# A change to a kernel

A Trainium2 kernel in raw Bass. Each change is traced through the code before it is run; then its result is given, and at the end why.

## The inputs

From the reference program:

~~~python
D_MODEL = 1024
BATCH = 1
SEQ = 512
DEPTH = 2
CHUNK = 64
EPS = 1e-6
D_RNN = 1536
RNN_BLOCKS = 16
BLOCK_W = D_RNN // RNN_BLOCKS
CONV_WIDTH = 4
LRU_C = 8.0
HEAD_DIM = 64
N_Q_HEADS = D_MODEL // HEAD_DIM
N_KV_HEADS = 2
GROUP = N_Q_HEADS // N_KV_HEADS
WINDOW = 128
WINDOW_CHUNKS = WINDOW // CHUNK
KEYS_PER_BLOCK = WINDOW_CHUNKS * CHUNK
NEG_INF = -1e30
D_FF = ((8 * D_MODEL // 3 + 255) // 256) * 256
kernel_name = "yoco_rglru_swa_sink_alibi_sandwich"
_drawn_inputs = setup_inputs
def setup_inputs(seed: int = 0) -> dict:
    key = jax.random.key(seed)
    ks = jax.random.split(key, 24)
    n_a = DEPTH // 2
    n_b = DEPTH - n_a
    f32 = jnp.float32
    nrm = lambda k, shape, fan: jax.random.normal(k, shape, f32) * fan ** -0.5
    gain = lambda k, shape: 1.0 + 0.05 * jax.random.normal(k, shape, f32)
    a0 = jax.random.uniform(ks[9], (n_a, D_RNN), f32, 0.9, 0.999)
    sig = a0 ** (1.0 / LRU_C)
    return {
        "x": jax.random.normal(ks[0], (BATCH, SEQ, D_MODEL), f32),
        "a_w_in": nrm(ks[1], (n_a, D_MODEL, 2 * D_RNN), D_MODEL),
        "a_conv_w": nrm(ks[2], (n_a, CONV_WIDTH, D_RNN), CONV_WIDTH),
        "a_conv_b": 0.01 * jax.random.normal(ks[3], (n_a, D_RNN), f32),
        "a_w_rg": nrm(ks[4], (n_a, RNN_BLOCKS, BLOCK_W, BLOCK_W), BLOCK_W),
        "a_b_rg": 0.01 * jax.random.normal(ks[5], (n_a, RNN_BLOCKS, BLOCK_W), f32),
        "a_w_ig": nrm(ks[6], (n_a, RNN_BLOCKS, BLOCK_W, BLOCK_W), BLOCK_W),
        "a_b_ig": 0.01 * jax.random.normal(ks[7], (n_a, RNN_BLOCKS, BLOCK_W), f32),
        "a_lam": jnp.log(sig / (1.0 - sig)),
        "a_w_out": nrm(ks[8], (n_a, D_RNN, D_MODEL), D_RNN),
        "kv_norm": gain(ks[10], (D_MODEL,)),
        "w_kv": nrm(ks[11], (D_MODEL, 2 * N_KV_HEADS * HEAD_DIM), D_MODEL),
        "b_w_q": nrm(ks[12], (n_b, D_MODEL, N_Q_HEADS * HEAD_DIM), D_MODEL),
        "b_sinks": jax.random.normal(ks[13], (n_b, N_Q_HEADS), f32),
        "b_w_o": nrm(ks[14], (n_b, N_Q_HEADS * HEAD_DIM, D_MODEL), N_Q_HEADS * HEAD_DIM),
        "ffn_w_gu": nrm(ks[15], (DEPTH, D_MODEL, 2 * D_FF), D_MODEL),
        "ffn_w_down": nrm(ks[16], (DEPTH, D_FF, D_MODEL), D_FF),
        "mix_pre": gain(ks[17], (DEPTH, D_MODEL)),
        "mix_post": gain(ks[18], (DEPTH, D_MODEL)),
        "ffn_pre": gain(ks[19], (DEPTH, D_MODEL)),
        "ffn_post": gain(ks[20], (DEPTH, D_MODEL)),
    }
def setup_inputs(seed=0):
    import zlib
    import numpy as np
    out = dict(_drawn_inputs(seed))
    spreads = {}
    factors = {'a_b_rg': 23.658, 'a_b_ig': 8.0}
    for name, (base, spread) in spreads.items():
        noise = np.random.default_rng([zlib.crc32(name.encode()), seed]).standard_normal(out[name].shape)
        drawn = base * np.exp(spread * noise) if base else spread * noise
        out[name] = __import__('jax').numpy.asarray(drawn.astype(out[name].dtype))
    for name, factor in factors.items():
        out[name] = (out[name] * factor).astype(out[name].dtype)
    return out
~~~

## The kernel

This version passes the check below. Parts that the changes do not touch are left out, as marked.

~~~python
import concourse.bass as bass
from concourse import mybir
from contextlib import ExitStack
F32 = mybir.dt.float32
F32R = mybir.dt.float32r
BF16 = mybir.dt.bfloat16
I32 = mybir.dt.int32
ALU = mybir.AluOpType
ACT = mybir.ActivationFunctionType
AX = mybir.AxisListType
P = 128
D, S, R, FF = 1024, 512, 1536, 2816
DC, RC, FC = D // P, R // P, FF // P
TC = S // P
BW = 96
HD, HEADS, CHUNK = 64, 16, 64
EPS = 1e-6
MASKED = 1e33
W_COLS = 1024
T_IN = 0
T_OUT = T_IN + 32
T_GU = [T_OUT + RC, 0]
T_DN = [T_GU[0] + 2 * FC, 0]
T_KV = T_DN[0] + FC
T_K, T_V = T_KV, T_KV + 2
T_Q = T_KV + 2
Q_TILE = [T_KV + 1, T_KV + 3] + [T_Q + m for m in range(2, DC)]
T_O = T_Q + DC
T_GU[1] = T_O + DC
T_DN[1] = T_GU[1] + 2 * FC
T_END = T_DN[1] + FC
LAST_K = 4
RI_AT = [0, 256, 640 - 128]
RI_COLS = 896
R_TILE, I_TILE = 6, 7
R_CONV_W, R_CONV_B, R_BRG, R_BIG, R_LAM, R_KV, R_Q, R_ROWS = 0, 48, 60, 72, 84, 96, 104, 112
START_PARTS = [(0, 0, 4), (0, 4, 8), (1, 0, 4), (1, 4, 8), (2, 0, 8), (3, 0, 8)]
PAIRS_H = HEADS // 2
WIN = 3 * CHUNK
Q_BANK = [1, 3] + [2] * 6
def is_gate_tile(t):
    return t < T_OUT and t % 8 >= R_TILE
def raw_before(t):
    t -= 4
    while t >= 0 and is_gate_tile(t):
        t -= 4
    return t
def dmas_of(t):
    return 2 if T_KV <= t < T_GU[1] and t not in (T_K, T_V) else 1
def raw_count(t):
    n = 0
    while t >= 0:
        n += 16 * dmas_of(t)
        t = raw_before(t)
    return n
def scaled_index(t):
    return t - T_KV
class Count:
    def __init__(self, sem):
        self.sem, self.n = sem, 0
    def inc(self, ins):
        ins.then_inc(self.sem, 1)
        self.n += 1
        return self.n
def trunk(nc, x, a_w_in, a_conv_w, a_conv_b, a_w_rg, a_b_rg, a_w_ig, a_b_ig, a_lam, a_w_out,
# ... lines 66 to 68 left out
    def sb(name, shape, dt=F32, offset=None):
        n = 2 if dt == BF16 else 4
        for d in shape[1:]:
            n *= d
        if offset is None:
            offset = at["top"]
            at["top"] += (n + 31) // 32 * 32
        at[name] = offset
        return nc.alloc_sbuf_tensor_at(name, shape, dt, offset=offset)
# ... lines 78 to 105 left out
    U = at["top"]
# ... lines 107 to 134 left out
    v_diag = sb("v_diag", [P, 2 * TC, 2, CHUNK])
    v_hi = sb("v_hi", [P, 2 * TC, P], F32R)
# ... lines 137 to 156 left out
    with ExitStack() as ctx:
        ps = ctx.enter_context(nc.psum_tensor("ps", [P, 8, S], F32))
        def bank(b):
            return ps[:, b, :]
        def acc(t):
            return ps[:, 2 * t:2 * t + 2, :].rearrange("p b n -> p (b n)")
        def turned_in(t):
            return ps[:, 2 * t:2 * t + 2, :].rearrange("p b (k n) -> p (b k) n", n=P)
        def turned_v(half):
            return bank(half).rearrange("p (c n) -> p c n", n=P)
        def sem(name):
            return ctx.enter_context(nc.semaphore(name))
# ... lines 169 to 189 left out
        tiles_done = sem("tiles_done")
# ... lines 191 to 229 left out
        vdiag_ready = sem("vdiag_ready")
        khi_ready = sem("khi_ready")
        v_turned = sem("v_turned")
        vhi_ready = sem("vhi_ready")
# ... lines 234 to 238 left out
        s_read = sem("s_read")
# ... lines 240 to 250 left out
        def post_at(b, t):
            return TC + 2 * TC * b + (t if b == 3 else 2 * t)
        def pre_at(b, t):
            return t if b < 0 else TC + 2 * TC * b + 2 * t + 1
        block = ctx.enter_context(nc.Block())
        @block.sync
        def _(sp):
            def raw_free(t):
                if raw_before(t) >= 0:
                    sp.wait_ge(w_lo_ready, raw_before(t) + 1)
            def chunks(t, src):
                raw_free(t)
                dst = raw[:, t % 4, :].rearrange("p (k n) -> p k n", n=P)
                sp.dma_start(dst, src).then_inc(raw_landed[t % 4], 16)
            def rows(t, src):
                raw_free(t)
                sp.dma_start(raw[:, t % 4, :], src).then_inc(raw_landed[t % 4], 16)
            def load_in(t):
                g, p = t // 8, t % 8
                half, m = (1, 3 * g + p) if p < 3 else (0, 3 * g + p - 3)
                chunks(t, win_v[:, :, half, m, :])
            def load_gates(t):
                g, which = t // 8, t % 8 - R_TILE
                if g == 0:
                    sp.wait_ge(zero_ready, 1)
                else:
                    sp.wait_ge(w_lo_ready, t - 8 + 1)
                for b, r0, n, k, p0 in ri_parts:
                    lo = RI_AT[k] + BW * b
                    sp.dma_start(ri_raw[p0:p0 + n, which, lo:lo + BW], rg_v[which][r0:r0 + n, b, g, :])\
                        .then_inc(ri_landed[which], 16)
            def load_gains(b):
                if b == 0:
                    sp.wait_ge(w_lo_ready, T_OUT)
                else:
                    sp.wait_ge(h_ready, TC * b)
                sp.dma_start(gpost[:, :], gain_post[b].broadcast_to([P, D])).then_inc(post_landed, 16)
                if b == 0 or b == 2:
                    if b == 2:
                        sp.wait_ge(hn_ready, TC)
                    sp.dma_start(gpre[:, :], gain_pre[b].broadcast_to([P, D])).then_inc(pre_landed, 16)
            def load_x(c):
                sp.dma_start(h[:, c, :], x[0, c * P:(c + 1) * P, :]).then_inc(x_landed[c], 16)
# ... lines 294 to 317 left out
            def load_ffn(f):
                for p in range(2 * FC):
                    chunks(T_GU[f] + p, gu_v[f][:, :, p % 2, p // 2, :])
                    if p == 10:
                        load_gains(2 * f + 1)
                for k in range(FC):
                    rows(T_DN[f] + k, dn_v[f][k])
            load_ffn(0)
            def load_queries(m):
                t = Q_TILE[m]
                raw_free(t)
                for g in range(2):
                    dst = raw[:, t % 4, :].rearrange("p (k n) -> p k n", n=P)[:, :, HD * g:HD * g + HD]
                    sp.dma_start(dst, q_v[:, :, g, m, :]).then_inc(raw_landed[t % 4], 16)
# ... lines 332 to 336 left out
            for m in range(DC):
                t = T_O + m
                raw_free(t)
                for g in range(2):
                    sp.dma_start(raw[HD * g:HD * g + HD, t % 4, :], o_v[g, m, :, :]).then_inc(raw_landed[t % 4], 16)
                if m == 0:
                    load_gains(2)
# ... lines 344 to 353 left out
        def _(pool):
            steps = Count(pool_steps)
            def then(ins):
                pool.wait_ge(pool_steps, steps.inc(ins))
# ... lines 358 to 368 left out
            nc.gpsimd.tensor_tensor(w_lo[:, 0, :], raw[:, 0, :], w_hi[:, 0, :].bitcast(F32), ALU.subtract)\
                .then_inc(w_lo_ready, 1)
            def scale_rows(t):
                pool.wait_ge(raw_landed[t % 4], raw_count(t))
                col = R_KV if t in (T_K, T_V) else R_Q
                tile = raw[:, t % 4, :].rearrange("p (k n) -> p k n", n=P)
                gains = rnn[:, col:col + DC].rearrange("p (k o) -> p k o", o=1).broadcast_to([P, DC, P])
                nc.gpsimd.tensor_tensor(tile, tile, gains, ALU.mult).then_inc(raw_scaled, 1)
# ... lines 377 to 380 left out
            nc.gpsimd.memset(k_hi[:, 0:CHUNK].bitcast(F32), 0.0)
            nc.gpsimd.memset(k_lo[:, 0:CHUNK].bitcast(F32), 0.0).then_inc(kpad_ready, 1)
        @block.scalar
        def _(act):
            def split_hi(t):
                if t >= T_END:
                    return
                if is_gate_tile(t):
                    which = t % 8 - R_TILE
                    act.wait_ge(ri_landed[which], 96 * (t // 8 + 1))
                elif T_KV <= t < T_O:
                    act.wait_ge(raw_scaled, scaled_index(t) + 1)
                else:
                    act.wait_ge(raw_landed[t % 4], raw_count(t))
                if t >= 4:
                    act.wait_ge(tiles_done, t - 3)
                if is_gate_tile(t):
                    nc.scalar.copy(w_hi[:, t % 4, 0:RI_COLS], ri_raw[:, t % 8 - R_TILE, :]).then_inc(w_hi_ready, 1)
                else:
                    nc.scalar.copy(w_hi[:, t % 4, :], raw[:, t % 4, :]).then_inc(w_hi_ready, 1)
            def root_mean_square(n, src):
                nc.scalar.activation(junk[:, :], src, ACT.Square, scale=D ** -0.5, accum_out=ss[:, n:n + 1])\
                    .then_inc(sq_ready, 1)
                act.wait_ge(sq_ready, n + 1)
                nc.scalar.activation(std[:, n:n + 1], ss[:, n:n + 1], ACT.Sqrt, bias=eps[:, 0:1]).then_inc(std_ready, 1)
            def x_high(b, t):
                act.wait_ge(turned, TC * b + t + 1)
                nc.scalar.copy(x_hi[:, :, t * P:(t + 1) * P], turned_in(t)).then_inc(xhi_ready, 1)
            act.wait_ge(eps_ready, 1)
            nc.scalar.activation(std[:, 32:33], eps[:, 0:1], ACT.Sqrt)
            def square_x(t):
                act.wait_ge(x_landed[t], 16)
                if t == 0:
                    act.wait_ge(ident_ready, 1)
                root_mean_square(pre_at(-1, t), h[:, t, :])
            def first_high(i):
                t, k0, k1 = START_PARTS[i]
                act.wait_ge(first_turned, i + 1)
                nc.scalar.copy(x_hi[:, k0:k1, t * P:(t + 1) * P], turned_in(t)[:, k0:k1, :]).then_inc(first_hi, 1)
            square_x(0)
            square_x(1)
# ... lines 422 to 432 left out
            def tanh_i(g):
                for j in range(3):
                    c = 3 * g + j
                    act.wait_ge(tiles_done, 8 * g + I_TILE + 1)
                    if g > 0:
                        act.wait_ge(ylo_ready, c - 2)
                    nc.scalar.activation(t_i[:, j, :], bank((12 * g + 9 + j) % 8), ACT.Tanh,
                                         bias=half_b[:, RC + c:RC + c + 1], scale=0.5).then_inc(ti_ready, 1)
            def tanh_r(g):
                for j in range(3):
                    c = 3 * g + j
                    if c == 0:
                        act.wait_ge(params_ready, 1)
                    act.wait_ge(tiles_done, 8 * g + R_TILE + 1)
                    if g > 0:
                        act.wait_ge(state_ready, c - 2)
                    nc.scalar.activation(t_u[:, j, :], bank((12 * g + 6 + j) % 8), ACT.Tanh,
                                         bias=half_b[:, c:c + 1], scale=0.5).then_inc(tr_ready, 1)
            def exp_tanh(g):
                act.wait_ge(tr_ready, 3 * g + 3)
                for j in range(3):
                    c = 3 * g + j
                    nc.scalar.activation(e_u[:, j, :], t_u[:, j, :], ACT.Exp, bias=sp4[:, c:c + 1], scale=sp4[:, c:c + 1])
                    nc.scalar.activation(t_u[:, j, :], t_u[:, j, :], ACT.Tanh, bias=sp2[:, c:c + 1],
                                         scale=sp2[:, c:c + 1]).then_inc(te_ready, 1)
            def roots(g):
                act.wait_ge(te_ready, 3 * g + 3)
                for j in range(3):
                    nc.scalar.activation(root[j], t_u[:, j, :], ACT.Sqrt, scale=0.25).then_inc(roots_ready, 1)
            def xc_high(g, j):
                act.wait_ge(conv_ready, 3 * g + j + 1)
                nc.scalar.copy(xc_hi[:, j, :], xc[:, j, :]).then_inc(xchi_ready, 1)
            def gelu(g, j):
                c = 3 * g + j
                act.wait_ge(tiles_done, 8 * g + 3 + j + 1)
                if c >= 4:
                    act.wait_ge(y_ready, c - 3)
                nc.scalar.activation(gate[:, c % 4, :], bank((12 * g + 3 + j) % 8), ACT.Gelu_apprx_tanh)\
                    .then_inc(gelu_ready, 1)
            def y_high(g, j):
                c = 3 * g + j
                act.wait_ge(y_ready, c + 1)
                nc.scalar.copy(y_hi[:, c, :], t_i[:, j, :]).then_inc(yhi_ready, 1)
            for g in range(5):
                t = 8 * g
# ... lines 478 to 510 left out
            def post(b, t):
                act.wait_ge(acc_ready, TC * b + t + 1)
                root_mean_square(post_at(b, t), acc(t))
            def pre(b, t):
                act.wait_ge(h_ready, TC * b + t + 1)
                root_mean_square(pre_at(b, t), h[:, t, :])
            def boundary(b):
# ... lines 518 to 526 left out
                x_high(b, 1)
                split_hi(n + 2)
                pre(b, 2)
                split_hi(n + 3)
                post(b, 3)
                x_high(b, 2)
                pre(b, 3)
                split_hi(n + 4)
                x_high(b, 3)
            boundary(0)
            def ffn(f):
                def silu(n):
                    act.wait_ge(tiles_done, T_GU[f] + 2 * n + 1)
                    nc.scalar.activation(hid_f[:, n, 1, :], bank(2 * n % 8), ACT.Silu).then_inc(silu_ready, 1)
                def hid_high(n):
                    act.wait_ge(hid_ready, FC * f + n + 1)
                    nc.scalar.copy(hid[:, n, 0, :], hid_f[:, n, 1, :]).then_inc(hidhi_ready, 1)
                for p in range(1, 2 * FC):
                    split_hi(T_GU[f] + p + 3)
                    if p % 2:
                        silu(p // 2)
                    else:
                        hid_high(p // 2 - 1)
                for k in range(FC - LAST_K):
                    split_hi(T_DN[f] + k + 3)
                    if k == 0:
                        hid_high(FC - 1)
            ffn(0)
            boundary(1)
            act.wait_ge(tiles_done, T_KV + 1)
            act.wait_ge(kpad_ready, 1)
            nc.scalar.mul(k_hi[:, CHUNK:], bank(0), HD ** -0.5).then_inc(khi_ready, 1)
            split_hi(T_Q + 2)
            def q_high(m):
                act.wait_ge(tiles_done, Q_TILE[m] + 1)
                if m >= 2:
                    act.wait_ge(s_ready, 2 * (m - 2) + 2)
                nc.scalar.copy(q_hi[:, m % 2, :], bank(Q_BANK[m])).then_inc(qhi_ready, 1)
            q_high(0)
            q_high(1)
            def v_high():
                for half in range(2):
                    act.wait_ge(v_turned, half + 1)
                    nc.scalar.copy(v_hi[:, 4 * half:4 * half + 4, :], turned_v(half)).then_inc(vhi_ready, 1)
            def exponentials(m, js):
                if js[0] == 0:
                    act.wait_ge(max_ready, m + 1)
                for j in js:
                    for g in range(2):
                        n = 2 * j + g
                        nc.scalar.activation(s_sb[:, m % 2, j, :, g, :], s_sb[:, m % 2, j, :, g, :], ACT.Exp,
                                             bias=sm[:, m % 2, 1, n:n + 1], accum_out=sm[:, m % 2, 3, n:n + 1])
                if js[-1] == TC - 1:
                    nc.scalar.activation(sm[:, m % 2, 4, :], sm[:, m % 2, 2, :], ACT.Exp).then_inc(p_exp, 1)
            def divided(m):
                act.wait_ge(den_ready, m + 1)
                for j in range(TC):
                    n = 2 * j + 1
                    ins = nc.scalar.mul(s_sb[:, m % 2, j, :, 1, :], s_sb[:, m % 2, j, :, 1, :], sm[:, m % 2, 5, n:n + 1])
                ins.then_inc(p1_ready, 1)
            def p_high(m, odd):
                act.wait_ge(pt_ready, 2 * m + odd + 1)
                n = 4 * P - odd * CHUNK
                nc.scalar.copy(p_hi[:, odd, :, :].rearrange("p c n -> p (c n)")[:, 0:n], ps[:, odd, 0:n])\
                    .then_inc(phi_ready, 1)
            def o_high(m):
                act.wait_ge(o_ready, m + 1)
                nc.scalar.copy(o_hi[:, m, :], bank(3)).then_inc(ohi_ready, 1)
            for m in range(-1, PAIRS_H):
                if m >= 1:
                    o_high(m - 1)
                if m >= 0:
                    divided(m)
                if m >= 0 and T_Q + m + 5 < T_O + 4:
                    split_hi(T_Q + m + 5)
                if m >= 0:
                    p_high(m, 0)
                    p_high(m, 1)
                if m + 1 < PAIRS_H:
                    exponentials(m + 1, [0, 1])
                if 0 <= m < PAIRS_H - 2:
                    q_high(m + 2)
                if m + 1 < PAIRS_H:
                    exponentials(m + 1, [2, 3])
                if m == -1:
                    v_high()
                    split_hi(T_Q + 3)
                    split_hi(T_Q + 4)
            o_high(PAIRS_H - 1)
            for t in range(T_O + 4, T_O + DC - 1):
                split_hi(t)
            boundary(2)
            ffn(1)
            split_hi(T_END - 1)
            for t in range(TC - 1):
                post(3, t)
            for half in range(2):
                act.wait_ge(last_acc, half + 1)
                nc.scalar.activation(junk[:, 0:S], bank(2 * TC - 2 + half), ACT.Square, scale=D ** -0.5,
                                     accum_out=last_ss[:, half:half + 1]).then_inc(last_sq, 1)
                act.wait_ge(last_sq, half + 1)
                if half == 0:
                    nc.scalar.activation(last_ss[:, 2:3], last_ss[:, 0:1], ACT.Identity, bias=eps[:, 0:1])\
                        .then_inc(last_sum, 1)
            act.wait_ge(last_sum, 1)
            n = post_at(3, TC - 1)
            nc.scalar.activation(std[:, n:n + 1], last_ss[:, 1:2], ACT.Sqrt, bias=last_ss[:, 2:3]).then_inc(std_ready, 1)
        @block.vector
        def _(dve):
            v = nc.vector
            steps = Count(dve_steps)
            def then(ins):
                dve.wait_ge(dve_steps, steps.inc(ins))
            def split_lo(t):
                if t >= T_END:
                    return
                dve.wait_ge(w_hi_ready, t + 1)
                if t == 1:
                    dve.wait_ge(w_lo_ready, 1)
                if is_gate_tile(t):
                    v.tensor_tensor(w_lo[:, t % 4, 0:RI_COLS], ri_raw[:, t % 8 - R_TILE, :],
                                    w_hi[:, t % 4, 0:RI_COLS].bitcast(F32), ALU.subtract).then_inc(w_lo_ready, 1)
                else:
                    v.tensor_tensor(w_lo[:, t % 4, :], raw[:, t % 4, :], w_hi[:, t % 4, :].bitcast(F32), ALU.subtract)\
                        .then_inc(w_lo_ready, 1)
            def reciprocal(n):
                dve.wait_ge(std_ready, n + 1)
                then(v.reciprocal(rstd[:, n:n + 1], std[:, n:n + 1]))
                return rstd[:, n:n + 1]
            def x_low(b, t):
                dve.wait_ge(xhi_ready, TC * b + t + 1)
                cols = slice(t * P, (t + 1) * P)
                v.tensor_tensor(x_lo[:, :, cols], turned_in(t), x_hi[:, :, cols].bitcast(F32), ALU.subtract)\
                    .then_inc(xlo_ready, 1)
            def normalise_x(i):
                t, k0, k1 = START_PARTS[i]
                n = pre_at(-1, t)
                r = reciprocal(n) if k0 == 0 else rstd[:, n:n + 1]
                if i == 0:
                    dve.wait_ge(gain_spread, 1)
                if t >= 2:
                    dve.wait_ge(first_turned, 2 * t - 2)
                cols = slice(k0 * P, k1 * P)
                v.scalar_tensor_tensor(out=work[:, t % 2, cols], in0=h[:, t, cols], scalar=r, in1=acc(3)[:, cols],
                                       op0=ALU.mult, op1=ALU.mult).then_inc(first_hn, 1)
            def first_low(i):
                t, k0, k1 = START_PARTS[i]
                dve.wait_ge(first_hi, i + 1)
                tok = slice(t * P, (t + 1) * P)
                v.tensor_tensor(x_lo[:, k0:k1, tok], turned_in(t)[:, k0:k1, :], x_hi[:, k0:k1, tok].bitcast(F32),
                                ALU.subtract).then_inc(first_lo, 1)
# ... lines 678 to 687 left out
            dve.wait_ge(rows_ready, 1)
            v.tensor_copy(rnn[:, :], ps[:, 3, 0:R_ROWS]).then_inc(rnn_ready, 1)
            dve.wait_ge(rnn_ready, 1)
            lam = rnn[:, R_LAM:R_LAM + RC]
# ... lines 692 to 695 left out
            def parameters():
# ... lines 697 to 721 left out
                then(v.tensor_copy(dist[:, 2, :], dist[:, 1, :]))
                v.memset(dist[:, 0, 0:CHUNK], MASKED).then_inc(params_ready, 1)
            def with_gate(g):
                for j in range(3):
                    dve.wait_ge(ti_ready, 3 * g + j + 1)
                    v.scalar_tensor_tensor(out=t_i[:, j, :], in0=t_i[:, j, :], scalar=1.0, in1=xc[:, j, :],
                                           op0=ALU.add, op1=ALU.mult).then_inc(gated_xc, 1)
            def recurrence(g, j):
                c = 3 * g + j
                dve.wait_ge(roots_ready, c + 1)
                v.scalar_tensor_tensor(out=t_u[:, j, :], in0=e_u[:, j, :], scalar=1.0, in1=t_u[:, j, :],
                                       op0=ALU.add, op1=ALU.mult)
                then(v.scalar_tensor_tensor(out=root[j], in0=e_u[:, j, :], scalar=1.0, in1=root[j],
                                            op0=ALU.add, op1=ALU.mult))
                v.tensor_scalar(t_u[:, j, :], t_u[:, j, :], -1.0, 1.0, ALU.mult, ALU.add)
                then(v.tensor_tensor(root[j], root[j], t_i[:, j, :], ALU.mult))
                v.tensor_tensor_scan(t_i[:, j, :], t_u[:, j, :], root[j], 0.0, ALU.mult, ALU.add)\
                    .then_inc(state_ready, 1)
            def gated_state(g, j):
                c = 3 * g + j
                dve.wait_ge(gelu_ready, c + 1)
                dve.wait_ge(state_ready, c + 1)
                v.tensor_tensor(t_i[:, j, :], t_i[:, j, :], gate[:, c % 4, :], ALU.mult).then_inc(y_ready, 1)
            def y_low(g, j):
                c = 3 * g + j
                dve.wait_ge(yhi_ready, c + 1)
                v.tensor_tensor(y_lo[:, c, :], t_i[:, j, :], y_hi[:, c, :].bitcast(F32), ALU.subtract)\
                    .then_inc(ylo_ready, 1)
            def conv(g, j):
                c = 3 * g + j
                src = bank((12 * g + j) % 8)
                dve.wait_ge(tiles_done, 8 * g + j + 1)
                if g > 0:
                    dve.wait_ge(gated_xc, c - 2)
# ... lines 756 to 766 left out
            def xc_low(g, j):
                dve.wait_ge(xchi_ready, 3 * g + j + 1)
                v.tensor_tensor(xc_lo[:, j, :], xc[:, j, :], xc_hi[:, j, :].bitcast(F32), ALU.subtract)\
                    .then_inc(xclo_ready, 1)
# ... lines 771 to 808 left out
            def after_post(b, t):
                r = reciprocal(post_at(b, t))
                if t == 0:
                    dve.wait_ge(post_landed, 16 * (b + 1))
                then(v.scalar_tensor_tensor(out=work[:, 0, :], in0=acc(t), scalar=r, in1=gpost[:, :], op0=ALU.mult,
                                            op1=ALU.mult))
                v.tensor_tensor(h[:, t, :], h[:, t, :], work[:, 0, :], ALU.add).then_inc(h_ready, 1)
            def after_pre(b, t):
                r = reciprocal(pre_at(b, t))
                if t > 0:
                    dve.wait_ge(turned, TC * b + t)
                if b == 1:
                    v.tensor_scalar(work[:, 1, :], h[:, t, :], r, None, ALU.mult).then_inc(hn_ready, 1)
                    return
                if t == 0:
                    dve.wait_ge(pre_landed, 16 * (b // 2 + 1))
                v.scalar_tensor_tensor(out=work[:, 1, :], in0=h[:, t, :], scalar=r, in1=gpre[:, :], op0=ALU.mult,
                                       op1=ALU.mult).then_inc(hn_ready, 1)
            def boundary(b):
# ... lines 828 to 840 left out
                x_low(b, 2)
                split_lo(n + 3)
                after_pre(b, 3)
                split_lo(n + 4)
                x_low(b, 3)
            boundary(0)
            def ffn(f):
                def gated(n):
                    dve.wait_ge(tiles_done, T_GU[f] + 2 * n + 2)
                    dve.wait_ge(silu_ready, FC * f + n + 1)
                    v.tensor_tensor(hid_f[:, n, 1, :], hid_f[:, n, 1, :], bank(2 * n % 8 + 1), ALU.mult)\
                        .then_inc(hid_ready, 1)
                def hid_low(n):
                    dve.wait_ge(hidhi_ready, FC * f + n + 1)
                    v.tensor_tensor(hid[:, n, 1, :], hid_f[:, n, 1, :], hid[:, n, 0, :].bitcast(F32), ALU.subtract)\
                        .then_inc(hidlo_ready, 1)
                for p in range(1, 2 * FC):
                    split_lo(T_GU[f] + p + 3)
                    if p % 2 == 0:
                        gated(p // 2 - 1)
                    elif p >= 3:
                        hid_low(p // 2 - 1)
                for k in range(FC - LAST_K):
                    split_lo(T_DN[f] + k + 3)
                    if k == 0:
                        gated(FC - 1)
                    if k == 1:
                        hid_low(FC - 1)
            ffn(0)
            boundary(1)
            def scale_rows(t):
                dve.wait_ge(raw_landed[t % 4], raw_count(t))
                tile = raw[:, t % 4, :].rearrange("p (k n) -> p k n", n=P)
                gains = rnn[:, R_Q:R_Q + DC].rearrange("p (k o) -> p k o", o=1).broadcast_to([P, DC, P])
                v.tensor_tensor(tile, tile, gains, ALU.mult).then_inc(raw_scaled, 1)
            dve.wait_ge(raw_scaled, 4)
            scale_rows(T_Q + 2)
            dve.wait_ge(khi_ready, 1)
            v.scalar_tensor_tensor(out=k_lo[:, CHUNK:], in0=bank(0), scalar=HD ** -0.5, in1=k_hi[:, CHUNK:].bitcast(F32),
                                   op0=ALU.mult, op1=ALU.subtract).then_inc(klo_ready, 1)
            def q_low(m):
                dve.wait_ge(qhi_ready, m + 1)
                v.tensor_tensor(q_lo[:, m % 2, :], bank(Q_BANK[m]), q_hi[:, m % 2, :].bitcast(F32), ALU.subtract)\
                    .then_inc(qlo_ready, 1)
            scale_rows(T_Q + 3)
            q_low(0)
            def biased(m, pair):
                dve.wait_ge(s_ready, 2 * m + pair + 1)
                js = slice(2 * pair, 2 * pair + 2)
                for g in range(2):
                    head = m + PAIRS_H * g
                    src = ps[:, 4 + 2 * pair + g, 0:2 * WIN].rearrange("p (c w) -> p c w", w=CHUNK)
                    into = s_sb[:, m % 2, js, :, :, :].rearrange("p j c g w -> p (j c) g w")[:, :, g, :]
                    away = dist[:, pair:pair + 2, :].rearrange("p j (c w) -> p (j c) w", w=CHUNK)
                    ins = v.scalar_tensor_tensor(out=into, in0=away, scalar=slopes[:, head:head + 1], in1=src,
                                                 op0=ALU.mult, op1=ALU.add)
                ins.then_inc(s_read, 1)
            def row_max(m):
                b = m % 2
                dve.wait_ge(s_read, 2 * (m + 1))
                then(v.tensor_reduce(sm[:, b, 0, :].rearrange("p (j g) -> p j g", g=2),
                                     s_sb[:, b, :, :, :, :].rearrange("p j c g w -> p j g c w"), AX.XY, ALU.max))
                sink = sinks[:, m, :, :].rearrange("p j g -> p (j g)")
                then(v.tensor_tensor(sm[:, b, 0, :], sm[:, b, 0, :], sink, ALU.max))
                v.tensor_scalar(sm[:, b, 1, :], sm[:, b, 0, :], -1.0, None, ALU.mult)
                v.tensor_tensor(sm[:, b, 2, :], sink, sm[:, b, 0, :], ALU.subtract).then_inc(max_ready, 1)
            def divided(m):
                b = m % 2
                dve.wait_ge(p_exp, m + 1)
                then(v.tensor_tensor(sm[:, b, 5, :], sm[:, b, 3, :], sm[:, b, 4, :], ALU.add))
                v.reciprocal(sm[:, b, 5, :], sm[:, b, 5, :]).then_inc(den_ready, 1)
                dve.wait_ge(den_ready, m + 1)
                for j in range(TC):
                    ins = v.tensor_scalar(s_sb[:, b, j, :, 0, :], s_sb[:, b, j, :, 0, :], sm[:, b, 5, 2 * j:2 * j + 1], None,
                                          ALU.mult)
                ins.then_inc(p0_ready, 1)
            def p_low(m, odd):
                dve.wait_ge(phi_ready, 2 * m + odd + 1)
                n = 4 * P - odd * CHUNK
                v.tensor_tensor(p_lo[:, odd, :, :].rearrange("p c n -> p (c n)")[:, 0:n], ps[:, odd, 0:n],
                                p_hi[:, odd, :, :].rearrange("p c n -> p (c n)")[:, 0:n].bitcast(F32), ALU.subtract)\
                    .then_inc(plo_ready, 1)
            def o_low(m):
                dve.wait_ge(ohi_ready, m + 1)
                v.tensor_tensor(o_lo[:, m, :], bank(3), o_hi[:, m, :].bitcast(F32), ALU.subtract).then_inc(olo_ready, 1)
            biased(0, 0)
            biased(0, 1)
            row_max(0)
            dve.wait_ge(tiles_done, T_V + 1)
            for g in range(2):
                head = slice(HD * g, HD * g + HD)
                ins = v.tensor_copy(v_diag[head, :, g, :], ps[head, 2, :].rearrange("p (c n) -> p c n", n=CHUNK))
            ins.then_inc(vdiag_ready, 1)
            split_lo(T_Q + 2)
            q_low(1)
            for half in range(2):
                dve.wait_ge(vhi_ready, half + 1)
                v.tensor_tensor(v_lo[:, 4 * half:4 * half + 4, :], turned_v(half),
                                v_hi[:, 4 * half:4 * half + 4, :].bitcast(F32), ALU.subtract).then_inc(v_ready, 1)
            split_lo(T_Q + 3)
            scale_rows(T_Q + 4)
            scale_rows(T_Q + 5)
            split_lo(T_Q + 4)
            for m in range(PAIRS_H):
                divided(m)
                if m >= 1:
                    o_low(m - 1)
                if m + 1 < PAIRS_H:
                    biased(m + 1, 0)
                    biased(m + 1, 1)
                    if m + 2 < PAIRS_H:
                        row_max(m + 1)
                if m + 2 == PAIRS_H:
                    split_lo(T_O + 3)
                p_low(m, 0)
                p_low(m, 1)
                if m + 2 == PAIRS_H:
                    row_max(m + 1)
                if m + 2 < PAIRS_H:
                    q_low(m + 2)
                    split_lo(T_Q + 5 + m)
                if T_Q + 6 + m < T_O:
                    scale_rows(T_Q + 6 + m)
            o_low(PAIRS_H - 1)
            for t in range(T_O + 4, T_O + DC - 1):
                split_lo(t)
            boundary(2)
            ffn(1)
            split_lo(T_END - 1)
            for t in range(TC - 1):
                after_post(3, t)
            for half in range(2):
                dve.wait_ge(last_sq, half + 1)
                cols = slice(half * S, half * S + S)
                v.tensor_tensor(work[:, 1, cols], bank(2 * TC - 2 + half), gpost[:, cols], ALU.mult)\
                    .then_inc(last_steps, 1)
            r = reciprocal(post_at(3, TC - 1))
            dve.wait_ge(last_steps, 2)
            for half in range(2):
# ... lines 980 to 983 left out
        def _(pe):
            def products(out_ps, hi_w, lo_w, hi_x, lo_x, first, final):
                nc.tensor.matmul(out_ps, hi_w, hi_x, start=first, stop=False)
                nc.tensor.matmul(out_ps, hi_w, lo_x, start=False, stop=False)
                return nc.tensor.matmul(out_ps, lo_w, hi_x, start=False, stop=final)
            def tile_ready(t):
                pe.wait_ge(w_lo_ready, t + 1)
            def columns(t, b, ks=range(DC), tok=slice(0, S)):
                for k in ks:
                    cols = slice(k * P, k * P + P)
                    ins = products(ps[:, b, tok], w_hi[:, t % 4, cols], w_lo[:, t % 4, cols], x_hi[:, k, tok],
                                   x_lo[:, k, tok], k == 0, k == DC - 1)
                return ins
            def rows(t, tok, hi, lo, first, final, halves=(0, 1)):
                for half in halves:
                    n = slice(half * S, half * S + S)
                    nc.tensor.matmul(bank(2 * tok + half), hi, w_hi[:, t % 4, n], start=first, stop=False)
                    nc.tensor.matmul(bank(2 * tok + half), hi, w_lo[:, t % 4, n], start=False, stop=False)
                for half in halves:
                    n = slice(half * S, half * S + S)
                    ins = nc.tensor.matmul(bank(2 * tok + half), lo, w_hi[:, t % 4, n], start=False, stop=final)
                return ins
            def turn(b, t, src):
                pe.wait_ge(hn_ready, TC * b + t + 1)
                for k in range(DC):
                    ins = nc.tensor.transpose(turned_in(t)[:, k, :], src[:, k * P:(k + 1) * P], ident[:, :])
                ins.then_inc(turned, 1)
            def token_half(b, i, first_tile, half):
                t = first_tile + i
                if half == 0:
                    tile_ready(t)
                pe.wait_ge(xlo_ready, TC * b + 2 * half + 2)
                ins = columns(t, i, tok=slice(half * S // 2, (half + 1) * S // 2))
                if half == 1:
                    ins.then_inc(tiles_done, 1)
            def down(b, first_tile, n_tiles, hi, lo, order, bank_free, k_ready, ahead=0):
                for t in (order if ahead else []):
                    bank_free(t)
                    for k in range(ahead):
# ... lines 1023 to 1027 left out
                        if t == order[-1]:
                            ins.then_inc(tiles_done, 1)
                for k in range(ahead, n_tiles - LAST_K):
                    tile_ready(first_tile + k)
                    k_ready(k)
                    for t in order:
# ... lines 1034 to 1036 left out
                        ins = rows(first_tile + k, t, hi(k)[:, tok], lo(k)[:, tok], k == 0, False)
                    ins.then_inc(tiles_done, 1)
            def drain(b, t, ks, first_tile, n_tiles, hi, lo, k_ready):
                tok = slice(t * P, (t + 1) * P)
                for k in ks:
# ... lines 1042 to 1045 left out
                    if t == TC - 1:
                        ins.then_inc(tiles_done, 1)
                    if k == n_tiles - 1:
                        if t == TC - 1:
                            pe.wait_ge(tiles_done, first_tile + n_tiles)
                            pe.sem_inc(acc_ready, 1)
                        else:
# ... lines 1053 to 1092 left out
            def first_turn(i):
                t, k0, k1 = START_PARTS[i]
                pe.wait_ge(first_hn, i + 1)
                for k in range(k0, k1):
                    ins = nc.tensor.transpose(turned_in(t)[:, k, :], work[:, t % 2, k * P:(k + 1) * P], ident[:, :])
                ins.then_inc(first_turned, 1)
            def first_half(i):
                tile_ready(i)
                for part in range(2):
                    pe.wait_ge(first_lo, 3 + part)
                    columns(i, i, range(4 * part, 4 * part + 4), slice(0, S // 2))
# ... lines 1104 to 1110 left out
            pe.wait_ge(params_landed, 16 * 8)
            nc.tensor.transpose(ps[:, 3, 0:R_ROWS], r_rows[0:R_ROWS, :], ident[0:R_ROWS, 0:R_ROWS]).then_inc(rows_ready, 1)
            pe.wait_ge(first_lo, 6)
            for i in range(3):
                columns(i, i, tok=slice(S // 2, S)).then_inc(tiles_done, 1)
            def gate_bank_free(n, g):
                if n < 3:
                    return
                if n == 3:
                    pe.wait_ge(rnn_ready, 1)
                if n < 8:
                    return
                before, j = (n - 8) // 12, (n - 8) % 12
                sem_of = [conv_ready, gelu_ready, tr_ready, ti_ready][j // 3]
                pe.wait_ge(sem_of, 3 * before + j % 3 + 1)
            def block_gates(g):
                t = [8 * g + R_TILE, 8 * g + I_TILE]
                def gate_bank(which, m):
                    return (12 * g + 6 + 3 * which + m) % 8
                def part(which, k, m, rows, n, last):
                    cols = slice(RI_AT[k] + P * m, RI_AT[k] + P * m + P)
                    w, xs = [(w_hi, xc_hi), (w_hi, xc_lo), (w_lo, xc_hi)][n]
                    return nc.tensor.matmul(bank(gate_bank(which, m)), w[rows, t[which] % 4, cols], xs[rows, k, :],
                                            start=False, stop=last and n == 2)
# ... lines 1135 to 1141 left out
                def beside(which):
                    for n in range(3):
                        part(which, 1, 0, slice(0, 64), n, True)
                        ins = part(which, 1, 2, slice(64, P), n, True)
                    return ins
                def across(first, last):
                    for n in range(3):
                        part(first, 0, 1, slice(96, P), n, last)
                        ins = part(1 - first, 2, 1, slice(0, 32), n, last)
                    return ins
# ... lines 1152 to 1154 left out
                pe.wait_ge(gates_across, g + 1)
                across(1, True).then_inc(tiles_done, 2)
            for g in range(4):
                for p in range(6):
# ... lines 1159 to 1161 left out
                    gate_bank_free(12 * g + p, g)
                    columns(8 * g + p, (12 * g + p) % 8).then_inc(tiles_done, 1)
                block_gates(g)
            def out_bank_free(t):
                if t == 0:
                    pe.wait_ge(gelu_ready, RC)
                elif t == 1:
                    pe.wait_ge(tr_ready, RC)
                else:
                    pe.wait_ge(ti_ready, RC - 2 if t == 2 else RC)
            def y_ready_for(k):
                pe.wait_ge(ylo_ready, k + 1)
# ... lines 1174 to 1176 left out
            def ffn(f):
                token_half(2 * f, 3, T_GU[f], 1)
                for n in range(2, FC):
                    if n >= 4:
                        pe.wait_ge(hid_ready, FC * f + n - 3)
                    for u in range(2):
                        t = T_GU[f] + 2 * n + u
                        tile_ready(t)
                        columns(t, 2 * n % 8 + u).then_inc(tiles_done, 1)
                def gu_bank_free(t):
                    n = {2: FC - 4, 3: FC - 3, 0: FC - 2, 1: FC - 1}[t]
                    pe.wait_ge(hid_ready, FC * f + n + 1)
                def hid_ready_for(k):
                    pe.wait_ge(hidlo_ready, FC * f + k + 1)
# ... lines 1191 to 1194 left out
            def turn_v():
                pe.wait_ge(vdiag_ready, 1)
                for half in range(2):
                    for c in range(4):
                        src = v_diag[:, 4 * half + c, :, :].rearrange("p g n -> p (g n)")
                        ins = nc.tensor.transpose(turned_v(half)[:, c, :], src, ident[:, :])
                    ins.then_inc(v_turned, 1)
            def scores(m):
                pe.wait_ge(qlo_ready, m + 1)
                if m == 0:
                    pe.wait_ge(klo_ready, 1)
                else:
                    pe.wait_ge(s_read, 2 * m)
                for pair in range(2):
                    for j in (2 * pair, 2 * pair + 1):
                        qs, keys = slice(j * P, (j + 1) * P), slice(j * P, j * P + WIN)
                        for n, (a, k) in enumerate(((q_hi, k_hi), (q_hi, k_lo), (q_lo, k_hi))):
                            for g in range(2):
                                head = slice(HD * g, HD * g + HD)
                                into = ps[:, 4 + 2 * pair + g, (j % 2) * WIN:(j % 2) * WIN + WIN]
                                ins = nc.tensor.matmul(into, a[head, m % 2, qs], k[head, keys], start=n == 0, stop=n == 2)
                    ins.then_inc(s_ready, 1)
            def queries(m, ks):
                if ks[0] == 0:
                    tile_ready(Q_TILE[m])
                    if m > 2:
                        pe.wait_ge(qlo_ready, m)
                ins = columns(Q_TILE[m], Q_BANK[m], ks)
                if ks[-1] == DC - 1:
                    ins.then_inc(tiles_done, 1)
            def turn_p(m):
                b = m % 2
                pe.wait_ge(p0_ready, m + 1)
                pe.wait_ge(p1_ready, m + 1)
                if m > 0:
                    pe.wait_ge(plo_ready, 2 * m)
                else:
                    pe.wait_ge(v_ready, 2)
                def turn_part(c, rows, j, part):
                    n = rows.stop - rows.start
                    col = (c // 2) * P + (CHUNK if n == CHUNK and rows.start == 0 else 0)
                    src = s_sb[rows, b, j, part, :, :].rearrange("p g w -> p (g w)")
                    return nc.tensor.transpose(ps[:, c % 2, col:col + n], src, ident[rows, rows])
                for j in range(TC):
                    ins = turn_part(2 * j + 1, slice(CHUNK, P), j, 2)
                ins.then_inc(pt_half, 1)
                for j in range(TC):
                    ins = turn_part(2 * j, slice(0, P), j, 1)
                ins.then_inc(pt_ready, 1)
                pe.wait_ge(pt_half, m + 1)
                for j in range(1, TC):
                    ins = turn_part(2 * j - 1, slice(0, CHUNK), j, 0)
                ins.then_inc(pt_ready, 1)
            def values(m):
                if m > 0:
                    pe.wait_ge(olo_ready, m)
                for odd in range(2):
                    pe.wait_ge(plo_ready, 2 * m + odd + 1)
                    for i in range(TC):
                        c = 2 * i + odd
                        n = min(P, S - c * CHUNK)
                        into = ps[:, 3, c * CHUNK:c * CHUNK + n]
                        nc.tensor.matmul(into, v_hi[:, c, :], p_hi[:, odd, i, 0:n], start=c == 0, stop=False,
                                         skip_group_check=True)
                        nc.tensor.matmul(into, v_hi[:, c, :], p_lo[:, odd, i, 0:n], start=False, stop=False,
                                         skip_group_check=True)
                        ins = nc.tensor.matmul(into, v_lo[:, c, :], p_hi[:, odd, i, 0:n], start=False, stop=bool(odd),
                                               skip_group_check=True)
                ins.then_inc(o_ready, 1)
            def o_rows(k, t, halves=(0, 1)):
                tok = slice(t * P, (t + 1) * P)
                return rows(T_O + k, t, o_hi[:, k, tok], o_lo[:, k, tok], k == 0, False, halves)
            scores(0)
            columns(T_V, 2, range(5, DC), slice(S // 2, S)).then_inc(tiles_done, 1)
            token_half(1, 3, T_KV, 1)
            turn_v()
            queries(2, range(0, 5))
            scores(1)
            turn_p(0)
            queries(2, range(5, DC))
            values(0)
            for m in range(1, PAIRS_H - 2):
                scores(m + 1)
                queries(m + 2, range(0, 5))
                turn_p(m)
                queries(m + 2, range(5, DC))
                values(m)
            m = PAIRS_H - 2
            scores(m + 1)
            turn_p(m)
            pe.wait_ge(s_read, 2 * PAIRS_H)
            pe.wait_ge(olo_ready, 4)
            for k in range(DC - LAST_K):
                tile_ready(T_O + k)
                o_rows(k, 2)
            values(m)
            for k in range(DC - LAST_K):
                o_rows(k, 3)
            turn_p(m + 1)
            pe.wait_ge(qlo_ready, PAIRS_H)
            for k in range(DC - LAST_K):
                o_rows(k, 1, (0,))
            values(m + 1)
            def o_ready_for(k):
                pe.wait_ge(olo_ready, k + 1)
            o_args = (T_O, DC, lambda k: o_hi[:, k, :], lambda k: o_lo[:, k, :])
            for k in range(DC - LAST_K):
                o_rows(k, 0)
                if k == 0:
                    o_ready_for(DC - 1)
                o_rows(k, 1, (1,)).then_inc(tiles_done, 1)
            boundary(2, *o_args, o_ready_for)
            ffn(1)
_INS = ["x", "a_w_in", "a_conv_w", "a_conv_b", "a_w_rg", "a_b_rg", "a_w_ig", "a_b_ig", "a_lam", "a_w_out", "kv_norm",
        "w_kv", "b_w_q", "b_sinks", "b_w_o", "ffn_w_gu", "ffn_w_down", "mix_pre", "mix_post", "ffn_pre", "ffn_post"]
def kernel(**inputs):
# ... lines 1311 to 1315 left out
    for name in _INS:
        a = np.ascontiguousarray(inputs[name])
        arrays[f"in_{name}"] = a
        args.append(nc.dram_tensor(f"in_{name}", a.shape, mybir.dt.from_np(a.dtype), kind="ExternalInput").ap())
    args.append(nc.dram_tensor("result", (1, S, D), F32, kind="ExternalOutput").ap())
# ... lines 1321 to 1324 left out
~~~

## The check

Each version is built for the chip and then run in the instruction-level simulator with its race detector on. The run must end, and the outputs must be finite and agree with the reference within bounds. A version can fail by a data race, a semaphore race, a deadlock, NaN or inf, wrong values, a read of memory that it has not written, or a refusal by the build. The simulator fills memory that was never written with NaN and refuses most reads of bytes that still belong to an earlier tile.

## Change 1, to the kernel above

~~~diff
--- before.py
+++ after.py
@@ -563,11 +563,14 @@
                     act.wait_ge(s_ready, 2 * (m - 2) + 2)
                 nc.scalar.copy(q_hi[:, m % 2, :], bank(Q_BANK[m])).then_inc(qhi_ready, 1)
             q_high(0)
+            split_hi(T_Q + 3)
+            act.wait_ge(tiles_done, T_V + 1)
+            for g in range(2):
+                head = slice(HD * g, HD * g + HD)
+                ins = nc.scalar.copy(v_diag[head, :, g, :], ps[head, 2, :].rearrange("p (c n) -> p c n", n=CHUNK))
+            ins.then_inc(vdiag_ready, 1)
+            split_hi(T_Q + 4)
             q_high(1)
-            def v_high():
-                for half in range(2):
-                    act.wait_ge(v_turned, half + 1)
-                    nc.scalar.copy(v_hi[:, 4 * half:4 * half + 4, :], turned_v(half)).then_inc(vhi_ready, 1)
             def exponentials(m, js):
                 if js[0] == 0:
                     act.wait_ge(max_ready, m + 1)
@@ -602,16 +605,14 @@
                 if m >= 0:
                     p_high(m, 0)
                     p_high(m, 1)
+                if m == 0:
+                    q_high(2)
                 if m + 1 < PAIRS_H:
                     exponentials(m + 1, [0, 1])
-                if 0 <= m < PAIRS_H - 2:
+                if 0 < m < PAIRS_H - 2:
                     q_high(m + 2)
                 if m + 1 < PAIRS_H:
                     exponentials(m + 1, [2, 3])
-                if m == -1:
-                    v_high()
-                    split_hi(T_Q + 3)
-                    split_hi(T_Q + 4)
             o_high(PAIRS_H - 1)
             for t in range(T_O + 4, T_O + DC - 1):
                 split_hi(t)
@@ -875,6 +876,8 @@
                 v.tensor_tensor(tile, tile, gains, ALU.mult).then_inc(raw_scaled, 1)
             dve.wait_ge(raw_scaled, 4)
             scale_rows(T_Q + 2)
+            scale_rows(T_Q + 3)
+            scale_rows(T_Q + 4)
             dve.wait_ge(khi_ready, 1)
             v.scalar_tensor_tensor(out=k_lo[:, CHUNK:], in0=bank(0), scalar=HD ** -0.5, in1=k_hi[:, CHUNK:].bitcast(F32),
                                    op0=ALU.mult, op1=ALU.subtract).then_inc(klo_ready, 1)
@@ -882,8 +885,9 @@
                 dve.wait_ge(qhi_ready, m + 1)
                 v.tensor_tensor(q_lo[:, m % 2, :], bank(Q_BANK[m]), q_hi[:, m % 2, :].bitcast(F32), ALU.subtract)\
                     .then_inc(qlo_ready, 1)
-            scale_rows(T_Q + 3)
+            scale_rows(T_Q + 5)
             q_low(0)
+            split_lo(T_Q + 2)
             def biased(m, pair):
                 dve.wait_ge(s_ready, 2 * m + pair + 1)
                 js = slice(2 * pair, 2 * pair + 2)
@@ -926,21 +930,14 @@
             biased(0, 0)
             biased(0, 1)
             row_max(0)
-            dve.wait_ge(tiles_done, T_V + 1)
-            for g in range(2):
-                head = slice(HD * g, HD * g + HD)
-                ins = v.tensor_copy(v_diag[head, :, g, :], ps[head, 2, :].rearrange("p (c n) -> p c n", n=CHUNK))
-            ins.then_inc(vdiag_ready, 1)
-            split_lo(T_Q + 2)
             q_low(1)
             for half in range(2):
+                dve.wait_ge(v_turned, half + 1)
+                v.tensor_copy(v_hi[:, 4 * half:4 * half + 4, :], turned_v(half)).then_inc(vhi_ready, 1)
                 dve.wait_ge(vhi_ready, half + 1)
                 v.tensor_tensor(v_lo[:, 4 * half:4 * half + 4, :], turned_v(half),
                                 v_hi[:, 4 * half:4 * half + 4, :].bitcast(F32), ALU.subtract).then_inc(v_ready, 1)
             split_lo(T_Q + 3)
-            scale_rows(T_Q + 4)
-            scale_rows(T_Q + 5)
-            split_lo(T_Q + 4)
             for m in range(PAIRS_H):
                 divided(m)
                 if m >= 1:
@@ -948,7 +945,7 @@
                 if m + 1 < PAIRS_H:
                     biased(m + 1, 0)
                     biased(m + 1, 1)
-                    if m + 2 < PAIRS_H:
+                    if 0 < m < PAIRS_H - 2:
                         row_max(m + 1)
                 if m + 2 == PAIRS_H:
                     split_lo(T_O + 3)
@@ -958,6 +955,10 @@
                     row_max(m + 1)
                 if m + 2 < PAIRS_H:
                     q_low(m + 2)
+                if m == 0:
+                    row_max(1)
+                    split_lo(T_Q + 4)
+                if m + 2 < PAIRS_H:
                     split_lo(T_Q + 5 + m)
                 if T_Q + 6 + m < T_O:
                     scale_rows(T_Q + 6 + m)
@@ -1270,8 +1271,8 @@
             turn_v()
             queries(2, range(0, 5))
             scores(1)
+            queries(2, range(5, DC))
             turn_p(0)
-            queries(2, range(5, DC))
             values(0)
             for m in range(1, PAIRS_H - 2):
                 scores(m + 1)
@@ -1282,12 +1283,13 @@
             m = PAIRS_H - 2
             scores(m + 1)
             turn_p(m)
-            pe.wait_ge(s_read, 2 * PAIRS_H)
+            pe.wait_ge(s_read, 2 * PAIRS_H - 1)
             pe.wait_ge(olo_ready, 4)
             for k in range(DC - LAST_K):
                 tile_ready(T_O + k)
                 o_rows(k, 2)
             values(m)
+            pe.wait_ge(s_read, 2 * PAIRS_H)
             for k in range(DC - LAST_K):
                 o_rows(k, 3)
             turn_p(m + 1)
~~~

### Trace

1. Hunks, in order.
- Act, before `q_high(1)`: adds `split_hi(T_Q + 3)`, a wait on `tiles_done`, two copies of bank 2 into `v_diag` with `vdiag_ready`, and `split_hi(T_Q + 4)`. `v_high` is removed.
- Act loop: `q_high(2)` moves before `exponentials(1, [0, 1])`, and the m == -1 block goes.
- DVE: `scale_rows` of T_Q+3 and T_Q+4 come before `k_lo`, T_Q+5 before `q_low(0)`, and `split_lo(T_Q + 2)` before `biased(0, 0)`.
- DVE: the `v_diag` copies go. The `v_hi` copies with `vhi_ready` arrive, waiting on `v_turned`.
- DVE loop: `row_max(1)` moves after `q_low(2)`, followed by `split_lo(T_Q + 4)`.
- PE: the end of `queries(2)` precedes `turn_p(0)`. The `s_read` wait splits into 15 and 16.

2. Numbers. T_GU[0]=44, T_DN[0]=88, T_K=110, T_V=112, T_Q=112, Q_TILE=[111,113,114..119], T_O=120. `ffn(0)` splits up to 88+17+3=108. Boundary's n is not printed. In boundary(0) the split of n+4 must precede the ffn's first, 44+4=48, so n+4=47. The same relation at boundary(1) gives 113. So `w_lo_ready` reaches 114 without any moved line.

3. Do the early scalings deadlock? `scale_rows(t)` needs the load of t, and the load waits for `w_lo_ready` t-3. For 114, 115, 116 and 117 that is 111, 112, 113 and 114, all supplied by boundary(1). Some load lines on sync are left out. The printed `raw_free` asks nothing of `k_lo` or later work. T_Q+6=118 at m=0 needs 115, and `split_lo(114)` now precedes it. At m=1, 119 needs 116, from `split_lo(115)` before the loop. Each tile 114..119 is scaled once: four before the loop, two inside it.

4. `raw_scaled`: DVE first waits for 4 (Pool's tiles 110..113), then increments alone. `split_hi(115)` needs 6 and `split_hi(116)` needs 7; both precede every DVE wait on `khi_ready`. `split_hi(117)` at m=0 needs 8, given before `q_low(0)`. Split order on Act stays 114, 115, 116, 117; on DVE it is 114 early, 115 before the loop, then 116 and 117 at m=0. The counts name the right tiles.

5. Slots of `w_hi`: `split_hi(115)` waits `tiles_done` 112 (tile 111 finished with slot 3). `split_hi(116)` waits 113 (V finished with slot 0). `split_lo` follows `w_hi_ready`, so it inherits those waits.

6. Can Act's wait for `tiles_done` 113 hang? PE reaches it by `scores(0)`, needing `qlo_ready` 1 and `klo_ready` 1, then `columns(T_V, ...)`. `khi_ready` and `qhi_ready` 1 both precede this wait on Act. DVE then runs `k_lo` and `q_low(0)` without anything later on Act. It closes. `q_high(1)` needs 114, from `token_half(1, 3, T_KV, 1)`, which sits before `turn_v` and does not need `vdiag_ready`.

7. New Act copies: ScalarE may read fp32 PSUM and write SBUF, each head uses partitions 0..63 or 64..127, and both sides have shape [64, 8, 64]. Who zeroed the other halves of `v_diag`? That line is left out. If Pool did it ahead of its final memset, Act has waited `kpad_ready`. If DVE did it before `k_lo`, `klo_ready` to PE and `tiles_done` 113 carry the order. Does the single increment on the second copy cover the first? The Trainium skill's PSUM page says the ScalarE queue is strict FIFO, so the last copy stands for both.

8. Bank 2: `split_lo(114)` used to follow the `v_diag` reads on DVE and thereby held back `queries(2)`. It no longer does. Could PE overwrite V under Act's read? Program order on PE is `turn_v()`, starting with `pe.wait_ge(vdiag_ready, 1)`, then `queries(2, range(0, 5))`. That wait closes it. Concurrent PE work meanwhile writes bank 3.

9. Banks 0 and 1 for `turn_v`: the readers `k_hi`, `k_lo`, `q_high(0)` and `q_low(0)` are covered by the waits in `scores(0)`. DVE now reads bank 0 after `v_turned` 1 while PE may write bank 1: different banks. The next writer, `turn_p(0)`, waits `v_ready` 2. Act no longer touches these banks then.

10. `v_hi` on DVE: PSUM fp32 to an F32R SBUF tile, a copy from one PSUM input. The skill's vector page warns that the pipeline drain does not make a same-engine read after write safe. Here `dve.wait_ge(vhi_ready, half + 1)` stands between copy and subtraction. PE sees `v_hi` through `v_ready`, incremented after both. Should rounding on this engine differ, `v_lo` is still the difference from the stored `v_hi`, so a large error is not indicated.

11. DVE before the loop: `row_max(0)`, then `q_low(1)` needs `qhi_ready` 2, issued by Act before `exponentials(0, ...)`. `v_turned` needs Act's `v_diag`, also earlier. `split_lo(115)` needs `w_hi_ready` 116, also earlier. No cycle.

12. m=0: DVE `divided(0)` takes `p_exp` 1, then `biased(1, *)` needs `s_ready` 4. PE gives this from `scores(1)` with `qlo_ready` 2 and `s_read` 2, then finishes tile 114 (`tiles_done` 115), then `turn_p(0)`. Act runs `divided(0)`, `split_hi(117)`, `p_high(0, 0)`, `p_high(0, 1)`, `q_high(2)`. DVE `p_low` twice, then `q_low(2)` needs `qhi_ready` 3. Would Act be stuck on `max_ready` 2 there? No: `q_high(2)` is ahead of `exponentials(1, [0, 1])`. Then `row_max(1)` frees Act, and `split_lo(116)` and `split_lo(117)` have their hi parts.

13. `q_high(2)` overwrites `q_hi` slot 0 after `s_ready` 2, when `scores(0)` has read it. `queries(3)` rewrites bank 2 only after `qlo_ready` 3. `values(0)` writes bank 3, whose `q_low(1)` read is ordered by `scores(1)`'s wait.

14. m=1 and middle trips: `row_max(m + 1)` precedes `p_low`; Act does `exponentials(m + 1, [0, 1])`, then `q_high(m + 2)`; DVE waits for it at `q_low`. Both loops agree. `row_max` indices are 0, 1, then 2..6 for m=1..5, then 7 at m=6: each once. `q_high` indices are 0, 1, 2, then 3..7.

15. Buffer `s_sb`: `biased(2, *)` writes slot 0 after `s_ready` 5, from `scores(2)`, which PE issues after `turn_p(0)`. The move of `queries(2)` does not alter that.

16. Last trips: `s_read` 15 means `biased(7, 0)` has read banks 4 and 5. `o_rows(k, 2)` writes banks 4 and 5, exactly those. `biased(7, 1)` reads 6 and 7, and `o_rows(k, 3)` writes them after the new wait for 16. `start` clears bits only in its own bank. `tile_ready(T_O + 3)` comes from DVE's `split_lo(T_O + 3)`, issued before `p_low(6, 0)`; nothing there needs `values(6)`.

17. Weighing: no count, bank or slot fails. The riskiest new access is Act's read of bank 2 into `v_diag` beside the earlier `split_lo(T_Q + 2)`; it closes with `pe.wait_ge(vdiag_ready, 1)` in `turn_v`. What remains is the unprinted zero fill and the aliasing of `v_diag`. The forecast is a pass.

Verdict before the run: it passes the check (chance of passing: 88 in 100).

### Result

The version passed the check. It also gave the right result on a Trainium2 chip.

## Why change 1 passed

A near version failed with a data race:

~~~text
PsumBankConflict: PSUM bank conflict (core 0): DVE READ(ps) and the earlier PE WRITE(ps) both use PSUM bank 2, partitions 0-31, and nothing orders them: the earlier instruction is PE instruction #3102 and engine DVE is only synchronized with PE instructions through #3075.
Prior Instruction I-6811 :  PE Matmult out=[dt.float32@ps_set+1024:[[4096, 128], [1, 512]]] in=[dt.float32r@x_hi_50_set:[[4096, 128], [1, 512]], dt.float32r@w_lo_54_set+2048:[[4096, 128], [1, 128]]] start_tensor_calc=False stop_tensor_calc=False tile_size=(128, 128) tile_position=(0, 0) 
[cut]
~~~

From that version to this one:

~~~diff
--- before.py
+++ after.py
@@ -565,4 +565,9 @@
             q_high(0)
             split_hi(T_Q + 3)
+            act.wait_ge(tiles_done, T_V + 1)
+            for g in range(2):
+                head = slice(HD * g, HD * g + HD)
+                ins = nc.scalar.copy(v_diag[head, :, g, :], ps[head, 2, :].rearrange("p (c n) -> p c n", n=CHUNK))
+            ins.then_inc(vdiag_ready, 1)
             split_hi(T_Q + 4)
             q_high(1)
@@ -926,9 +931,4 @@
             biased(0, 1)
             row_max(0)
-            dve.wait_ge(tiles_done, T_V + 1)
-            for g in range(2):
-                head = slice(HD * g, HD * g + HD)
-                ins = v.tensor_copy(v_diag[head, :, g, :], ps[head, 2, :].rearrange("p (c n) -> p c n", n=CHUNK))
-            ins.then_inc(vdiag_ready, 1)
             q_low(1)
             for half in range(2):
@@ -959,4 +959,5 @@
                     row_max(1)
                     split_lo(T_Q + 4)
+                if m + 2 < PAIRS_H:
                     split_lo(T_Q + 5 + m)
                 if T_Q + 6 + m < T_O:
@@ -1268,7 +1269,6 @@
             columns(T_V, 2, range(5, DC), slice(S // 2, S)).then_inc(tiles_done, 1)
             token_half(1, 3, T_KV, 1)
-            queries(2, range(0, 2))
             turn_v()
-            queries(2, range(2, 5))
+            queries(2, range(0, 5))
             scores(1)
             queries(2, range(5, DC))
~~~

The risk is bank 2. It holds V until `v_diag` is copied, and `queries(2, ...)` writes it next, because `Q_BANK[2]` is 2. The change issues `split_lo(T_Q + 2)` earlier on DVE, so `tile_ready(114)` no longer waits for the V reads as it did in the starting kernel. What orders them is `pe.wait_ge(vdiag_ready, 1)` in `turn_v()`, ahead of `queries(2, range(0, 5))`.

The near version ran `queries(2, range(0, 2))` before `turn_v()`, with the copy on DVE after `row_max(0)`. Its message names a DVE read and PE #3102 on bank 2. The matmul takes `x_hi` at chunk 0 and `w_lo` at +2048, which is slot 2 of 1024 columns: 114 % 4 = 2. That is the third product of k = 0. The DVE read is likely the g = 0 `v_diag` copy; the message does not print it.

Putting all of `queries(2)` behind the wait closes the pair. Moving the copy to Act makes it earlier, and `vdiag_ready` still follows it. The PE reorder alone was not run. The diff also puts `split_lo(T_Q + 5 + m)` back under `if m + 2 < PAIRS_H:`. In the near version it ran only at m = 0, so tiles 118 to 122 had no low split. That is a separate fault, which the message does not report. The rule, that unordered accesses by two engines to one bank and quadrant conflict, comes from the message and from the skill's PSUM page, which reports a hardware error for it.

The trace in hindsight. The forecast was right. Step 8 decided it: it asked whether PE could overwrite V under Act's read and closed this with the wait in `turn_v()`, the very order the near version broke. The recounts hold: `raw_scaled` 6, 7 and 8 for tiles 115 to 117, `tiles_done` 112 and 113, and `s_read` 15 after `biased(7, 0)`. Steps 2 and 3 partly rest on the left-out `boundary` and load lines. Step 7 left the zero fill of `v_diag` open and took FIFO order as enough for one increment to cover both copies. The pass with correct values speaks for the fill and for those inferred lines; on the FIFO point the simulator pass and the one correct chip result show no fault, but prove no general rule.

To carry over. When a split or scaling is moved earlier on one engine, check whether its semaphore was also holding a PSUM writer back, and find the explicit wait that still puts the bank's last read before the new write in the writer's own program order.
